# A change to a kernel

A Trainium2 kernel in Tile for eight cores. Each change is traced through the code before it is run; then its result is given, and at the end why.

## The inputs

From the reference program:

~~~python
D_MODEL = 1024
BATCH = 1
SEQ = 2048
DEPTH = 1
GRID_W = 64
CTX_LEN = 256
N_HEADS = 8
HEAD_DIM = 64
D_ATTN = N_HEADS * HEAD_DIM
D_HYENA = 512
HYENA_ORDER = 2
FILTER_HIDDEN = 64
POS_BANDS = 16
POS_FEATS = 1 + 2 * POS_BANDS
DECAY_TARGET = 1e-2
DECAY_FAST_PCT = 0.3
DECAY_SLOW_PCT = 1.5
D_FF = 2816
CONV_WIDTH = 3
WIN_ROWS = 8
WIN_COLS = 16
ROPE_BASE = 10000.0
RMS_EPS = 1e-6
N_BRANCHES = 2
N_MOD = 6
D_IN = 3 * D_ATTN + (HYENA_ORDER + 1) * D_HYENA + N_BRANCHES * D_MODEL
kernel_name = 'hybrid_na_hyena_convffn_dit_block'
~~~

The reference program's inputs, by name, type and shape, before any split over the cores:

~~~text
x: bfloat16 [1, 2048, 1024]
c: bfloat16 [1, 1024]
ctx: bfloat16 [1, 256, 1024]
c_ctx: bfloat16 [1024]
w_mod: bfloat16 [1, 1024, 6144]
b_mod: bfloat16 [1, 6144]
norm_mix_pre: bfloat16 [1, 1024]
norm_mix_post: bfloat16 [1, 1024]
norm_ffn_pre: bfloat16 [1, 1024]
norm_ffn_post: bfloat16 [1, 1024]
w_in: bfloat16 [1, 1024, 5120]
b_in: bfloat16 [1, 5120]
na_rpb: bfloat16 [1, 8, 15, 31]
hy_conv_w: bfloat16 [1, 3, 1536]
hy_conv_b: bfloat16 [1, 1536]
hy_filt_w1: bfloat16 [1, 33, 64]
hy_filt_b1: bfloat16 [1, 64]
hy_filt_w2: bfloat16 [1, 64, 64]
hy_filt_b2: bfloat16 [1, 64]
hy_filt_w3: bfloat16 [1, 64, 1024]
hy_filt_b3: bfloat16 [1, 1024]
hy_sin_freq: bfloat16 [1, 2, 64]
hy_decay: bfloat16 [1, 2, 512]
hy_skip: bfloat16 [1, 512]
w_o_na: bfloat16 [1, 512, 1024]
w_o_hy: bfloat16 [1, 512, 1024]
w_out: bfloat16 [1, 1024, 1024]
ffn_w_up: bfloat16 [1, 1024, 5632]
ffn_conv_w: bfloat16 [1, 3, 5632]
ffn_conv_b: bfloat16 [1, 5632]
ffn_w_down: bfloat16 [1, 2816, 1024]
~~~

## The kernel

This version passes the check below. Parts that the changes do not touch are left out, as marked.

~~~python
import math
import ml_dtypes
import numpy as np
import concourse.bass as bass
from concourse import mybir
from concourse.libnrt import PhysicalAddress, get_dma_mask_from_physical, logical_to_physical_core_id
BF = mybir.dt.bfloat16
F32 = mybir.dt.float32
AF = mybir.ActivationFunctionType
ALU = mybir.AluOpType
AX = mybir.AxisListType
NPBF = ml_dtypes.bfloat16
# ... lines 13 to 15 left out
T = 256
W = 290
# ... lines 18 to 27 left out
def _consts():
# ... lines 29 to 32 left out
    sq, pq, sk, pk = (np.zeros((128, 128)) for _ in range(4))
    for i in range(64):
        sq[i, i] = 1.0
# ... lines 36 to 88 left out
    fwd = np.stack([np.cos(th), -np.sin(th)], axis=2).astype(NPBF)
# ... lines 90 to 98 left out
    rope = np.stack([np.cos(ang), np.sin(ang)], axis=1)
    rope = np.concatenate([rope, rope], axis=0).astype(NPBF)
# ... lines 101 to 120 left out
    pair = np.zeros((128, 128), np.float32)
    for i in range(128):
        pair[i, i % 64] = 1.0
        pair[i, 64 + i % 64] = 1.0
# ... lines 125 to 132 stand in the diff
    items = sorted([(s, 0, n, x) for n, (s, x) in enumerate(zip(chain, _CHAIN))] + [(s, 1, n, ("gates", n)) for n, s in enumerate(gates)])
    plan = {}
# ... lines 135 to 142 stand in the diff
    C = _consts()
    dram = {k: nc.inline_tensor(v, name="cst_" + k) for k, v in C.items()}
    L = dict(_CONST_LAYOUT)
    out = outs[0]
    cst = tc.alloc_tile_pool(name="cst", bufs=1)
    w8p = tc.alloc_tile_pool(name="w8", bufs=4)
    act = tc.alloc_tile_pool(name="act", bufs=1)
    ps = tc.alloc_tile_pool(name="ps", bufs=1, space=bass.MemoryType.PSUM)
    drp = tc.alloc_tile_pool(name="drp", bufs=1, space=bass.MemoryType.DRAM)
    def mm_ps(name, dtype=F32, shape=None):
        return ps.tile(shape or [128, 512], dtype, name=name, tag="mm", bufs=4)
    def big_ps(name):
        return ps.tile([128, 1024], F32, name=name, tag="big", bufs=2)
# ... lines 156 to 158 left out
    V, S, G, PE = nc.vector, nc.scalar, nc.gpsimd, nc.tensor
# ... lines 160 to 166 left out
    rA, rB, rC = rAt[:], rBt[0:64], rCt[:]
# ... lines 168 to 182 left out
    def a2a(dst, src):
        exchange(dst, src, rearrange="R p S f -> S p R f")
    wt = act.tile([128, 512], BF, name="wt", tag="t1", bufs=4)
    V.memset(wt[:], 0.0)
    def warm(n, t=None):
        t = wt if t is None else t
        p = mm_ps("warm")
        for _ in range(n):
            PE.matmul(p[:], t[:, 0:128], t[:, 0:512], start=True, stop=True)
    RA_ = cst.tile([16, 128], BF, name="RA_", tag="ra")
    RB_ = cst.tile([120, 128], BF, name="RB_")
    def K(name, p0=0, p1=128):
        a, b = L[name]
        return cbt[p0:p1, a:b]
# ... lines 197 to 204 left out
    nc.scalar.dma_start(out=cbt[:, 0:256], in_=dram["cb"][:, 0:256])
    nc.scalar.dma_start(out=xh[1:33, :], in_=ins["ctx"][0])
    colf = cst.tile([128, 4], F32, name="colf")
    nc.scalar.dma_start(out=colf[:], in_=dram["colf"][:])
# ... lines 209 to 211 left out
    wma = act.tile([128, 8, 256], BF, name="wma", tag="FA")
# ... lines 213 to 217 left out
    def load_w(nm, o, parts=1, tag="w8"):
        t = w8p.tile([128, 8, 512], BF, name="w" + nm, tag=tag, bufs=2 if tag == "wx" else None)
        n = 512 // parts
        for h in range(parts):
            nc.sync.dma_start(out=t[:, :, n * h : n * h + n], in_=wi[:, :, 512 * o + n * h : 512 * o + n * h + n])
        wp[nm] = t
    wp["vh"] = w8p.tile([128, 8, 512], BF, name="wvh", tag="w8")
    def vh_half(h):
        nc.sync.dma_start(out=wp["vh"][:, :, 256 * h : 256 * h + 256], in_=wi[:, :, 2560 + 256 * h : 2816 + 256 * h])
    zft = act.tile([67, 1024], F32, name="zft", tag="f8a")
    zf = zft[:]
    nc.sync.dma_start(out=zf, in_=dram["zf"][:])
    nc.sync.dma_start(out=RB_[72:120], in_=rows(ins["b_mod"][0, :]))
    for i, nm in enumerate(("norm_mix_pre", "norm_mix_post", "norm_ffn_pre", "norm_ffn_post")):
        nc.sync.dma_start(out=RB_[40 + 8 * i : 48 + 8 * i], in_=rows(ins[nm][0, :]))
    nc.sync.dma_start(out=RB_[0:40], in_=rows(ins["b_in"][0]))
    ident = K("ident")
    ones = K("ones")
    epsc = colf[:, 3:4]
    w1s = cst.tile([67, 128], BF, name="w1s")
    w2s = cst.tile([128, 128], BF, name="w2s")
    w3s = cst.tile([128, 128], BF, name="w3s")
    w3a, w3x = (act.tile([128, 128], BF, name=n, tag="t1", bufs=4) for n in ("w3a", "w3x"))
    sfb = cst.tile([128, 2, 2, 64], BF, name="sfb")
    RC_ = cst.tile([16, 128], BF, name="RC_")
    RD_ = cst.tile([8, 128], BF, name="RD_")
    rp = cst.tile([15, 128], BF, name="rp", tag="rp")
    for t in (w1s, w2s, w3s, w3a, w3x, RC_, RD_, rp):
# ... lines 246 to 248 left out
    for l in range(2):
        nc.gpsimd.dma_start(out=sfb[:, l], in_=two(ins["hy_sin_freq"][0, l : l + 1, :]).broadcast_to([128, 2, 64]))
    for d in range(2):
        c0 = 64 * d
        nc.gpsimd.dma_start(out=w1s[33 * d : 33 * d + 33, c0 : c0 + 64], in_=ins["hy_filt_w1"][0])
    nc.gpsimd.dma_start(out=halves(w1s[66:67, :]), in_=two(ins["hy_filt_b1"][0:1, :]).broadcast_to([1, 2, 64]))
# ... lines 255 to 258 left out
    for d in range(2):
        c0 = 64 * d
# ... lines 261 to 268 left out
    bful = act.tile([128, 15, 64], BF, name="bful")
    bint = act.tile([128, 13, 64], BF, name="bint")
    bed = {i: act.tile([128, 12, 64], BF, name=f"bed{i}") for i in (0, 1, 14, 15)}
# ... lines 272 to 277 left out
    pt = mm_ps("pt", BF, [128, 1024])
# ... lines 279 to 305 left out
    pm = mm_ps("pm")
# ... lines 307 to 312 left out
    warm(1)
    for k in range(8):
        PE.matmul(pss[:, 0:W], ones, sqx[:, k, :], start=(k == 0), stop=(k == 7))
# ... lines 316 to 318 left out
    kr_ = act.tile([128, 2048], BF, name="krt", tag="a1")
    V.memset(kr_[0:64, :], 0.0)
    V.memset(rXt[64:128], 0.0)
    rst = act.tile([128, W], F32, name="rst")
    rsb = act.tile([128, W + 1], BF, name="rsb")
    S.activation(rst[:], pss[:, 0:W], AF.Ln, scale=1.0 / D, bias=epsc)
    S.activation(rsb[:, 1:291], rst[:], AF.Exp, scale=-0.5)
    V.tensor_copy(rsb[:, 0:1], rsb[:, 290:291])
    modA = act.tile([128, 16, 2], F32, name="modA")
    modB = act.tile([128, 32], F32, name="modB")
# ... lines 329 to 335 stand in the diff
    nc.gpsimd.dma_start(out=toe[:], in_=_rd(rpd, 0, [[1, 64], [128, 15], [1, 64]]))
    edge = cst.tile([128, 2], F32, name="edge")
    nc.gpsimd.dma_start(out=edge[:], in_=dram["edge"][bass.ds(gp, 1), :].broadcast_to([128, 2]))
    gate = drp.tile([128, 4], F32, name="gate")
# ... lines 340 to 347 stand in the diff
    nc.sync.dma_start(out=vbias[:], in_=ins["b_in"][0:1, 1024:1536].broadcast_to([128, 512]))
    R2 = cst.tile([128, 128], BF, name="R2", tag="rp")
    R3 = cst.tile([48, 128], BF, name="R3", tag="ra")
    fcw = ins["ffn_conv_w"][0].rearrange("t (a b) -> (t a) b", b=128)
    nc.sync.dma_start(out=R2[:], in_=fcw[0:128])
    nc.sync.dma_start(out=R3[0:4], in_=fcw[128:132])
    nc.sync.dma_start(out=R3[4:48], in_=ins["ffn_conv_b"][0].rearrange("(a b) -> a b", b=128))
# ... lines 355 to 361 stand in the diff
    gates_n = [0]
    def after(ap):
        t = drp.tile(list(ap.shape), BF, name=f"after{gates_n[0]}")
        gates_n[0] += 1
        nc.sync.dma_start(out=t[:], in_=ap)
# ... lines 367 to 372 left out
    def mlp_post(layer, n, p):
        sl = slice(n * 512, n * 512 + 512)
        rn = act.tile([128, 512], F32, name="rn", tag="rr", bufs=2)
        if layer == 0:
            V.tensor_scalar(rn[:], p, MAGIC, None, ALU.add)
        else:
            V.tensor_scalar(rn[:], p, b2c[:, 0:1], MAGIC, ALU.add, ALU.add)
        V.scalar_tensor_tensor(rn[:], rn[:], MAGIC, p, ALU.subtract, ALU.subtract)
        bias = b2c[:, 1:2] if layer else 0.0
        S.activation((h1 if layer == 0 else h2)[:, sl], rn[:], AF.Sin, scale=-SIN2PI, bias=bias)
    cols = cst.tile([128, 120], F32, name="cols")
    pt = mm_ps("pt2", BF, [128, 1024])
    PE.transpose(pt[:, 0:120], RB_[:], ident[0:120, 0:120])
    V.tensor_copy(cols[:], pt[:, 0:120])
    hT = act.tile([128, 8, W], BF, name="hT", tag="hT")
    pl1 = []
    def l1p(n):
        return pl1[n // 2][:, 512 * (n % 2) : 512 * (n % 2) + 512]
    def l1_mm(n):
        if n % 2 == 0:
            pl1.append(big_ps("pf1"))
        PE.matmul(l1p(n), w1f[:], zf[:, n * 512 : n * 512 + 512], start=True, stop=True)
    for n in range(2):
        l1_mm(n)
    warm(4)
    for k in range(8):
        V.tensor_tensor(hT[:, k, :], xT[:, k, 0:W], rsb[:, 0:W], ALU.mult)
    mall_v = mall[:].rearrange("p r (i j) -> p (r i) j", j=2)
    V.tensor_tensor(modA[:], mall_v, cols[:, 72:88].rearrange("p (i o) -> p i o", o=1).broadcast_to([128, 16, 2]), ALU.add)
    mc = act.tile([128, 7, 8], F32, name="mc")
    gpre = cols[:, 40:48]
    V.scalar_tensor_tensor(mc[:, 0], modA[:, 8:16, 0], 1.0, gpre, ALU.add, ALU.mult)
    V.scalar_tensor_tensor(mc[:, 1], modA[:, 8:16, 1], 1.0, gpre, ALU.add, ALU.mult)
    for k in range(8):
        if k % 3 == 2:
            S.activation(hT[:, k, 0:258], hT[:, k, 0:258], AF.Identity, scale=mc[:, 0, k : k + 1], bias=modA[:, k, 0:1])
        else:
# ... lines 410 to 418 stand in the diff
    V.tensor_scalar(qb[:], cols[:, 0:4], 0.125, None, ALU.mult)
    dbg("hT", hT)
    sA = act.tile([128, 8, T], BF, name="sA", tag="sA")
    sB = act.tile([64, 8, T], BF, name="sB", tag="sB")
    sC = act.tile([128, 8, T], BF, name="sC", tag="sC")
    sV = act.tile([128, 8, 2, 64], BF, name="sV", tag="xh")
    sX = act.tile([64, 8, 32], BF, name="sX")
    sU = act.tile([32, 8, 64], BF, name="sU")
    def proj(nm, bc, buf, p0, c1, m):
        p = mm_ps("pj")
        for k in range(8):
            PE.matmul(p[:, 1:c1], wp[nm][:, k, m * 128 : m * 128 + 128], hT[:, k, 1:c1], start=(k == 0), stop=(k == 7))
        proj_post(nm, bc, buf, p0, m, p)
    def proj_post(nm, bc, buf, p0, m, p):
        for h in range(2):
            s = 2 * m + h
            pin = slice(64 * h, 64 * h + 64)
            bias = (qb if nm == "q" else cols)[pin, bc + m : bc + m + 1]
            sc = 0.125 if nm == "q" else 1.0
            pairs = [(buf[p0 : p0 + 64, s, :], p[pin, 1:257])]
            if nm == "k":
                pairs.append((sX[:, s, :], p[pin, 258:W]))
            for o_, i_ in pairs:
                if m % 2 == 0:
                    S.activation(o_, i_, AF.Identity, bias=bias, scale=sc)
                elif nm == "q":
                    V.tensor_scalar(o_, i_, sc, bias, ALU.mult, ALU.add)
                else:
                    V.tensor_scalar(o_, i_, bias, None, ALU.add)
    pvb = big_ps("pvb")
    vps = [pvb[:, 0:512], mm_ps("pj"), pvb[:, 512:1024], mm_ps("pj")]
    for k in range(8):
        for m in range(4):
            PE.matmul(vps[m][:, 1:257], wp["vh"][:, k, m * 128 : m * 128 + 128], hT[:, k, 1:257], start=(k == 0), stop=(k == 7))
# ... lines 453 to 458 stand in the diff
        p = mm_ps("pf")
# ... lines 460 to 466 stand in the diff
            V.tensor_copy(colC[:], pt[:, 0:16])
            V.scalar_tensor_tensor(b2c[:, 0:1], colC[:, 11:12], 1.0 / (2 * math.pi), colC[:, 12:13], ALU.mult, ALU.mult)
            V.tensor_scalar(b2c[:, 1:2], b2c[:, 0:1], SIN2PI, None, ALU.mult)
# ... lines 470 to 475 stand in the diff
    def filt_ex(n):
        exs[n] = ex = act.tile([128, 512], F32, name="ex", tag="rr", bufs=2)
        S.activation(ex[:], iot[:], AF.Exp, scale=dec[:, 1:2], bias=dec[:, 2 + n : 3 + n])
    V.tensor_copy(w3x[64:128, 0:64], w3a[64:128, 0:64])
    V.tensor_copy(w3x[64:128, 64:128], w3s[64:128, 64:128])
    def filt_mm(n):
        sl, ex = slice(n * 512, n * 512 + 512), exs[n]
        p = big_ps("pf3")
        if n < 2:
            PE.matmul(p[:, 0:512], w3s[:], h2[:, sl], start=True, stop=True)
# ... lines 486 to 490 left out
        V.scalar_tensor_tensor(kk[:, sl], p[:, 0:512], colC[:, 8:9], ex[:], ALU.add, ALU.mult)
        if n == 0:
            V.memset(kk[64:128, 0:1], 0.0)
    def filt_abs(n):
# ... lines 495 to 517 stand in the diff
                V.scalar_tensor_tensor(dec[:, 2 + n : 3 + n], dec[:, 1:2], 512.0 * n, dec[:, 2:3], ALU.mult, ALU.add)
            filt_ex(0)
        elif m == 2:
            filt_mm(0)
# ... lines 522 to 526 left out
    kd = drp.tile([2, 64, 2048], BF, name="kd")
    kr = act.tile([128, 16, 128], BF, name="kr", tag="a4")
    def bias_full(a, b):
        p = big_ps("pbz")
        n = (b - a) * 64
        PE.matmul(p[:, 0:n], K("flip", 0, 64), toe[:, a:b, :], start=True, stop=True)
        V.tensor_tensor(
            bful[:, a:b, :],
            p[:, 0:n].rearrange("p (j c) -> p j c", c=64),
# ... lines 536 to 546 stand in the diff
            filt_ex(2)
            filt_abs(1)
        elif m == 1:
            filt_mm(2)
# ... lines 551 to 553 left out
            filt_abs(2)
            bias_full(0, 8)
        else:
            filt_abs(3)
# ... lines 558 to 583 stand in the diff
        V.reciprocal(ksum[:, 1:2], pks[:, 0:1])
        V.tensor_scalar(kb[:], kk[:], ksum[:, 1:2], None, ALU.mult)
# ... lines 586 to 604 stand in the diff
            )
        else:
            for k in range(8):
                for g in range(4):
                    PE.matmul(p[32 * g : 32 * g + 32, 0:128], hT[:, k, c0 : c0 + n], wp["v"][:, k, 128 * g : 128 * g + 128], start=(k == 0), stop=(k == 7))
            for g in range(4):
                V.tensor_tensor(
                    sU[:, 2 * g : 2 * g + 2, :], p[32 * g : 32 * g + 32, 0:128].rearrange("p (s c) -> p s c", s=2),
# ... lines 613 to 621 stand in the diff
        nc.sync.dma_start(out=vx[:, h, :], in_=_rd(rU, 64 * r0, [[64, 4], [512, 32], [1, 64]]))
# ... lines 623 to 676 stand in the diff
    load_w("g2", 8)
    load_w("g3", 9)
    dbg("zz", zz)
    def stage2(src, mats, k0, n, name):
        p = mm_ps(name)
        pv = p[:].rearrange("p (k s c) -> p k s c", k=4, s=2)
        for k in range(n):
            PE.matmul(pv[:, k], mats[:, k0 + k, 0, :], src[:, 1:3, k0 + k, :], start=True, stop=False)
            PE.matmul(pv[:, k], mats[:, k0 + k, 1, :], src[:, 0:2, k0 + k, :], start=False, stop=True)
        return pv
    HA = act.tile([128, 3, 17, 64], BF, name="HA", tag="FA")
    Hs = act.tile([128, 17, 2, 64], BF, name="Hs")
    def s1(g):
        p = mm_ps("pk1")
        for e in range(2):
            PE.matmul(p[:, 204 * e : 204 * e + 204], kr[:, g + e, :], K("s1k"), start=True, stop=True)
        dst_ = HA[:].rearrange("p a b c -> p (a b) c")[:, :, g * 4 : g * 4 + 8].rearrange("p m (e c) -> p e m c", e=2)
        src_ = p[:, 0:408].rearrange("p (e a c) -> p e a c", e=2, c=4)
        if g % 4 == 0:
            S.activation(dst_, src_, AF.Copy)
        else:
            V.tensor_copy(dst_, src_)
    def s2(k0):
        n = min(4, 17 - k0)
        pv = stage2(HA, fwd, k0, n, "pk2")
        if k0 % 8 == 0:
            S.activation(Hs[:, k0 : k0 + n], pv[:, 0:n], AF.Copy)
        else:
            V.tensor_copy(Hs[:, k0 : k0 + n], pv[:, 0:n])
    todo = {}
    def fill(slot):
        for name, *args in FILL.get(slot, ()):
            todo[name](*args)
    gt = act.tile([128, 16, 258], BF, name="gt", tag="f8a")
    def gates(j):
        p = mm_ps("pg")
        for k in range(8):
            PE.matmul(p[:, 0:258], wp[f"g{j // 4}"][:, k, (j % 4) * 128 : (j % 4) * 128 + 128], hT[:, k, 0:258], start=(k == 0), stop=(k == 7))
        S.activation(gt[:, j, :], p[:, 0:258], AF.Tanh, scale=0.5, bias=gbh[:, j : j + 1])
        V.tensor_scalar(gt[:, j, :], gt[:, j, :], 0.5, 0.5, ALU.mult, ALU.add)
    todo["gates"] = gates
    wov = []
    g2 = drp.tile([64, 8], BF, name="gate2")
    nc.sync.dma_start(out=g2[:], in_=kr_[64:128, 0:8])
    for h in range(2):
        t = w8p.tile([128, 4, D], BF, name="wov", tag="wx", bufs=2)
        for i, nm in enumerate(("w_o_na", "w_o_hy")):
            nc.sync.dma_start(out=t[64 * i : 64 * i + 64], in_=ins[nm][0].rearrange("(r p) n -> p r n", p=64)[:, 4 * h : 4 * h + 4, :])
        wov.append(t)
    wout = []
    for h in range(2):
        t = w8p.tile([128, 8, 512], BF, name="wout", tag="w8")
        nc.sync.dma_start(out=t[:], in_=w8v(ins["w_out"][0])[:, :, 512 * h : 512 * h + 512])
        wout.append(t)
    def mod_b():
        pm = mm_ps("pmb")
        for i in range(4):
            for k in range(8):
                PE.matmul(pm[:, i : i + 1], wmb[:, k, i * 128 : i * 128 + 128], ct[:, 0:1, k], start=(k == 0), stop=(k == 7))
# ... lines 736 to 741 left out
    V.tensor_copy(vm[64:128], vx[0:64, 0:1, :].broadcast_to([64, 12, 64]))
    YS = act.tile([128, 8, 258], BF, name="YS", tag="sq")
    V.memset(YS[:, 0, 0:1], 0.0)
    V.memset(YS[:, 7, 257:258], 0.0)
    st_ = {}
    def geom(i):
# ... lines 748 to 753 stand in the diff
        bt = (bint if inter else bed[i])[:].rearrange("p a b -> p (a b)")
        sp = big_ps("sp")
        q = slice(i * 128, i * 128 + 128)
        PE.matmul(sp[:, 0:512], flat["A"][:, q], kr_[:, k0 : k0 + 512], start=True, stop=True)
        if inter:
            PE.matmul(sp[:, 512:576], flat["A"][:, q], kr_[:, k0 + 512 : k0 + 576], start=True, stop=True)
        PE.matmul(sp[:, nn:tot], flat["A"][:, q], kc, start=True, stop=True)
        mx = act.tile([128, 4], F32, name="mx", bufs=3)
        pr = act.tile([128, 832], BF, name="pr", bufs=2)
        V.tensor_tensor_reduce(sp[:, 0:tot], sp[:, 0:tot], bt[:, 0:tot], 1.0, -3.0e38, ALU.add, ALU.max, mx[:, 3:4])
        V.tensor_scalar(mx[:, 0:1], mx[:, 3:4], -1.0, None, ALU.mult)
        st_[i] = (sp, mx, pr, tot)
    def soft(i):
        sp, mx, pr, tot = st_[i]
        S.activation(pr[:, 0:tot], sp[:, 0:tot], AF.Exp, bias=mx[:, 0:1], accum_out=mx[:, 1:2])
# ... lines 769 to 772 left out
    def chunks_of(i):
        inter, k0, nn = geom(i)
        c = [(c * 128, vs[:, k0 // 128 + c, :]) for c in range(4)]
# ... lines 776 to 788 left out
    def values(i):
        po = mm_ps("po")
# ... lines 791 to 795 left out
        for h in range(2):
            S.activation(YS[0:64, i // 2, 1 + 128 * h : 129 + 128 * h], po[64 * h : 64 * h + 64, 0:128], AF.Copy)
    za = []
    def z1(g):
        if not za:
            za.append(act.tile([128, 3, 17, 64], BF, name="ZA", tag="FA"))
        ZA = za[0]
        p = mm_ps("pz1")
        PE.matmul(p[:, 0:408], zr[:, g, :], K("s1z"), start=True, stop=True)
        o_ = ZA[:].rearrange("p a b c -> p (a b) c")[:, :, g * 8 : g * 8 + 8]
        i_ = p[:, 0:408].rearrange("p (a c) -> p a c", c=8)
        if g % 2:
            V.tensor_copy(o_, i_)
        else:
            S.activation(o_, i_, AF.Copy)
    YA = act.tile([128, 3, 17, 64], BF, name="YA", tag="f8b")
    def z2(k0):
        n = min(4, 17 - k0)
        pv = stage2(za[0], fwd, k0, n, "pz2")
        zs = act.tile([128, 4, 2, 64], BF, name="zs", tag="t1", bufs=4)
        S.activation(zs[:, 0:n], pv[:, 0:n], AF.Copy)
        t1 = act.tile([128, 4, 2, 64], BF, name="tz1", tag="t2", bufs=2)
        t2 = act.tile([128, 4, 2, 64], BF, name="t2", bufs=2)
        hr = Hs[:, k0 : k0 + n, 0:1, :].broadcast_to([128, n, 2, 64])
        hi = Hs[:, k0 : k0 + n, 1:2, :].broadcast_to([128, n, 2, 64])
        G.tensor_tensor(t1[:, 0:n], zs[:, 0:n], hr, ALU.mult)
        G.tensor_tensor(t2[:, 0:n], zs[:, 0:n], hi, ALU.mult)
        G.tensor_tensor(YA[:, 1, k0 : k0 + n, :], t1[:, 0:n, 0, :], t2[:, 0:n, 1, :], ALU.subtract)
        G.tensor_tensor(YA[:, 2, k0 : k0 + n, :], t1[:, 0:n, 1, :], t2[:, 0:n, 0, :], ALU.add)
        G.tensor_scalar(YA[:, 0, k0 : k0 + n, :], YA[:, 2, k0 : k0 + n, :], -1.0, None, ALU.mult)
    Bs = act.tile([128, 16, 32, 4], BF, name="Bs", tag="sA")
    Bv = Bs[:].rearrange("p g j c -> p j g c")
    def z3(k0):
        n = min(4, 17 - k0)
        pv = stage2(YA, inv, k0, n, "pz3")
        S.activation(Bv[:, k0 : k0 + n], pv[:, 0:n, 0, :].rearrange("p k (g c) -> p k g c", c=4), AF.Copy)
        a = 1 if k0 == 0 else 0
        if k0 < 16:
            V.tensor_copy(Bv[:, 16 + k0 + a : 16 + k0 + n], pv[:, a:n, 1, :].rearrange("p k (g c) -> p k g c", c=4))
    BT = act.tile([128, 16, 128], BF, name="BT", tag="a4")
    def z4(h):
        p = mm_ps("pbt", BF, [128, 1024])
        for g in range(8):
            gg = 8 * h + g
            PE.transpose(p[:, g * 128 : g * 128 + 128], Bs[:, gg].rearrange("p j c -> p (j c)"), ident)
# ... lines 841 to 847 stand in the diff
            n = (2 * q + h) * 4
            PE.matmul(p[64 * h : 64 * h + 64, :], K("e4"), BT[:, n : n + 4, :], start=True, stop=True)
        for h in range(2):
            n = (2 * q + h) * 4
            S.activation(y4[:, n : n + 4, :], p[64 * h : 64 * h + 64, :].rearrange("p (g m) -> p g m", g=4), AF.Copy)
    def z6():
        nc.sync.dma_start(out=_rd(yd, 0, [[128, 64], [4 * 2048, 16], [1, 128]]), in_=y4[:])
        nc.sync.dma_start(out=yc[64:128, :], in_=yd[:])
    def z7():
        V.tensor_tensor(
            YS[64:128, :, 1:257],
            yc[64:128, :].rearrange("p (s t) -> p s t", s=8),
            cC[64:128, :].rearrange("p (s t) -> p s t", s=8),
            ALU.mult,
        )
        halos(slice(64, 128))
        a2a(YR[64:128], YS[64:128])
    def halos(p):
        V.tensor_copy(YS[p, 1:8, 0], YS[p, 0:7, 256])
        V.tensor_copy(YS[p, 0:7, 257], YS[p, 1:8, 1])
    mcb = act.tile([128, 8], BF, name="mcb")
    def mods():
        V.tensor_tensor(modB[:], mallB[:].rearrange("p r i -> p (r i)"), cols[:, 88:120], ALU.add)
        V.tensor_tensor(mc[:, 2], modB[:, 0:8], cols[:, 48:56], ALU.mult)
        V.scalar_tensor_tensor(mc[:, 3], modB[:, 16:24], 1.0, cols[:, 56:64], ALU.add, ALU.mult)
        V.tensor_tensor(mc[:, 4], modB[:, 24:32], cols[:, 64:72], ALU.mult)
        V.tensor_copy(mcb[:], mc[:, 4])
# ... lines 875 to 881 stand in the diff
        if i < 16:
            scores(i)
        fill((i, 0))
        if i >= 2:
# ... lines 886 to 893 left out
    halos(slice(0, 64))
    a2a(YR[0:64], YS[0:64])
    mid.__exit__(None, None, None)
    dbg("YR", YR)
    TOKS = [(0, 2, 0), (64, 2, 512), (128, 2, 1024), (192, 4, 1536), (224, 4, 1792)]
    GR = {}
    for N, tag in ((2, "zr"), (4, "rV")):
        M, per = 128 // N, 8 // N
        GR[N] = act.tile([128, 128 * per], BF, name=f"GR{N}", tag=tag)
        p = mm_ps("pgr")
        for k in range(8):
            g, o = k // per, k % per * 128
            PE.matmul(p[M * g : M * g + M, o : o + 128], mcb[:, k : k + 1].broadcast_to([128, M]), ident, start=True, stop=True)
# ... lines 907 to 910 left out
    def load_up(c):
        wu = w8p.tile([128, 8, 2, 256], BF, name="wu", tag="wx" if c in (2, 3, 8, 9) else "w8", bufs=2 if c in (2, 3, 8, 9) else None)
# ... lines 913 to 925 left out
    def merge_k(k):
        pa, pb = mm_ps("pa"), mm_ps("pb")
        for r in range(8):
            PE.matmul(pa[:, 0:NH], wov[r // 4][0:64, r % 4, k * 128 : k * 128 + 128], YR[0:64, r, :], start=(r == 0), stop=(r == 7))
            PE.matmul(pb[:, 0:NH], wov[r // 4][64:128, r % 4, k * 128 : k * 128 + 128], YR[64:128, r, :], start=(r == 0), stop=(r == 7))
        m1 = act.tile([128, 2, NH], BF, name="m1", tag="t2", bufs=2)
        V.tensor_tensor(m1[:, 0, :], pa[:, 0:NH], gt[:, k, :], ALU.mult)
        V.tensor_tensor(m1[:, 1, :], pb[:, 0:NH], gt[:, 8 + k, :], ALU.mult)
        V.tensor_tensor(mT[:, k, :], m1[:, 0, :], m1[:, 1, :], ALU.add)
    def wout_mm(p, j, k):
        PE.matmul(p, wout[j // 4][:, k, (j % 4) * 128 : (j % 4) * 128 + 128], mT[:, k, :], start=(k == 0), stop=(k == 7))
    wu0 = load_up(0)
    wus = act.tile([128, 8, 2, 256], BF, name="wus", tag="f8b")
    wub = act.tile([128, 4], F32, name="wub")
    shb = act.tile([128, 8], BF, name="shb")
    V.tensor_copy(shb[:], modB[:, 8:16])
    def shift_mm():
        p = mm_ps("pwb")
# ... lines 944 to 947 left out
    def scale_w(k):
        S.activation(wus[:, k], wu0[:, k], AF.Copy, scale=mc[:, 3, k : k + 1])
# ... lines 950 to 959 left out
    sq = act.tile([128, 8, W], BF, name="sq2", tag="sq")
    oT = act.tile([128, 8, NH], BF, name="oT", tag="a3")
    pss = mm_ps("pss2")
# ... lines 963 to 989 left out
    sq = act.tile([128, 8, W], BF, name="sq3", tag="sq")
# ... lines 991 to 1020 left out
    rinv = act.tile([128, NH], F32, name="rinv", tag="t2", bufs=2)
    S.activation(rinv[:], rst2[0][:, 0:NH], AF.Exp, scale=0.5)
    rbe = act.tile([128, NH], BF, name="rbe", tag="t2", bufs=2)
    G.tensor_copy(rbe[:], rb[:, 0:NH])
    G.tensor_tensor(rbe[:, 0:258:257], rbe[:, 0:258:257], edge[:], ALU.mult)
    h2T = act.tile([128, 8, NH], BF, name="h2T", tag="hT")
    def shift(k):
        if k in (2, 4, 6):
            S.activation(h2T[:, k, :], h2T[:, k, :], AF.Identity, scale=mc[:, 3, k : k + 1], bias=modB[:, 8 + k : 9 + k])
        else:
            V.tensor_scalar(h2T[:, k, :], h2T[:, k, :], mc[:, 3, k : k + 1], modB[:, 8 + k : 9 + k], ALU.mult, ALU.add)
# ... lines 1032 to 1038 left out
            shift(k - 1)
        if k >= 2:
            ends(k - 2)
    S.preload_act_table_set("gelu_apprx_tanh_and_others")
    us = act.tile([128, 4, NH], F32, name="us", tag="a3")
# ... lines 1044 to 1049 stand in the diff
    for k in range(8):
        for i, t in enumerate(tiles1):
            h, v = i // 2, i % 2
            PE.matmul(t[:, 0:NH], wu1[:, k, v, h * 128 : h * 128 + 128], h2T[:, k, :], start=(k == 0), stop=(k == 7))
    ggs = [act.tile([128, 8, T], BF, name="gg", tag="r" + n) for n in "BCA"]
    gg = lambda j: ggs[j // 8][:, j % 8, :]
    held = []
    def up_post(ps2, jt):
        col = lambda v, t: fcol[:, 44 * t + jt + 22 * v : 44 * t + jt + 22 * v + 1]
        u1 = [act.tile([128, T], F32, name="u1", tag="t1", bufs=4) for _ in range(2)]
        u2 = [act.tile([128, T], BF, name="u2", bufs=4) for _ in range(2)]
        for v, p in enumerate(ps2):
            S.activation(u1[v][:], p[:, 1:257], AF.Identity, scale=col(v, 1), bias=col(v, 3))
        gelu()
        for v, p in enumerate(ps2):
            V.scalar_tensor_tensor(u1[v][:], p[:, 0:256], col(v, 0), u1[v][:], ALU.mult, ALU.add)
        for v, p in enumerate(ps2):
            V.scalar_tensor_tensor(u2[v][:], p[:, 2:258], col(v, 2), u1[v][:], ALU.mult, ALU.add)
# ... lines 1068 to 1130 left out
    with tc.collective(replica_groups=RG, sems=len(TOKS), shared_outs=[t[:] for t in allo]) as cc2:
        def row_done(b, acc, t0, st):
            t_0, N, c0 = TOKS[b]
# ... lines 1134 to 1143 left out
        for b, (t_0, N, c0) in enumerate(TOKS):
# ... lines 1145 to 1155 left out
            t0 = act.tile([128, 512], BF, name="t0", tag="t1", bufs=4)
# ... lines 1157 to 1161 left out
        for arm in tc.SwitchCoreId([mybir.EngineType.Pool, mybir.EngineType.SP]):
# ... lines 1163 to 1165 left out
            for sem, (dst_, src_, _) in zip(cc2.sems, pieces):
# ... lines 1167 to 1170 left out
            if rank == 0:
                senders = [logical_to_physical_core_id(arm.logical + i, arm.node_id_4) for i in range(8)]
                inc = sum(get_dma_mask_from_physical(i, first).bit_count() for i in senders)
                for sem, (dst_, _, stores) in zip(cc2.sems, pieces):
# ... lines 1175 to 1180 left out
def _rd(t, off, ap):
    a = t[:]
    return bass.AP(tensor=a.tensor, offset=a.offset + off, ap=ap)
~~~

## The check

Each version is built for the chip and then run in the instruction-level simulator with its race detector on. The run must end, and the outputs must be finite and agree with the reference within bounds. A version can fail by a data race, a semaphore race, a deadlock, NaN or inf, wrong values, a read of memory that it has not written, or a refusal by the build. The simulator fills memory that was never written with NaN and refuses most reads of bytes that still belong to an earlier tile. Tile gives a tile its slot at its first write; tiles of one tag take their slots in the order in which the code first writes them, while other ready work may be reordered; a deadlock over slots is found when the kernel is built. The race detector takes semaphore waits and drains, with what follows from them, as order. Queue order serves between TensorE's matmuls and transposes, except in the row-tile case below; on another engine it does not order a compute instruction's write after an earlier compute instruction's read, whatever the distance. It also counts as data races, when nothing orders them, two engines on one PSUM bank and 32-partition quadrant, reads included; two matmuls from different row tiles of one tiling mode into one bank and quadrant; and two Pool instructions in which different Q7 cores both read or both write the same 16 partitions, the cores being counted from each operand's start partition. A wait on an engine's compute instruction covers its earlier compute instructions. Most reads of SBUF or PSUM bytes last written under another tensor's name are refused, padding included.

## Change 1, to the kernel above

~~~diff
--- before.py
+++ after.py
@@ -125,8 +125,9 @@
     return dict(cb=cb, fwd=fwd, inv=inv, rope=rope, zf=zf, edge=edge, colf=colf, pair=pair, quad=np.tile(np.eye(32, dtype=np.float32), (4, 4)))
 _CHAIN = (
     [("s1", g) for g in range(0, 16, 2)] + [("s2", k) for k in range(0, 17, 4)]
-    + [("z1", g) for g in range(8)] + [("z2", k) for k in range(0, 17, 4)] + [("edges",), ("modb",)] + [("z3", k) for k in range(0, 17, 4)]
-    + [("z4", 0), ("z4", 1), ("z5", 0), ("z5", 1), ("z6",), ("mods",), ("z7",)]
+    + [("z1", g) for g in range(8)] + [("z2", k) for k in range(0, 17, 4)]
+    + [("xp", m) for m in range(4)] + [("edges",), ("modb",)] + [("z3", k) for k in range(0, 17, 4)]
+    + [("x0", 0), ("x0", 2), ("z4", 0), ("z4", 1), ("z5", 0), ("z5", 1), ("z6",), ("mods",), ("z7",)]
 )
 _SLOTS = ["mid", "hs", "pre"] + [(i, h) for i in range(18) for h in range(2)] + ["post"]
 def _fill(chain, gates):
@@ -135,8 +136,8 @@
     for s, _, _, x in items:
         plan.setdefault(_SLOTS[s], []).append(x)
     return plan
-CH = [0, 0, 0, 0, 0, 0, 0, 0, 1, 1, 1, 1, 1, 4, 4, 6, 7, 8, 8, 8, 8, 10, 13, 14, 17, 17, 17, 17, 18, 20, 24, 24, 24, 26, 27, 29, 30, 30, 31, 37]
-GA = [0, 7, 13, 17, 18, 18, 21, 21, 22, 29, 31, 33, 34, 37, 38, 39]
+CH = [3, 3, 5, 5, 6, 7, 7, 8, 9, 9, 9, 10, 10, 8, 9, 10, 11, 11, 12, 12, 13, 13, 14, 15, 16, 17, 14, 16, 19, 21, 23, 25, 18, 20, 22, 24, 27, 25, 27, 28, 29, 30, 31, 31, 33, 37]
+GA = [2, 4, 6, 8, 10, 12, 14, 16, 18, 20, 22, 26, 30, 34, 38, 39]
 FILL = _fill(CH, GA)
 def kernel(tc, ins, outs):
     nc = tc.nc
@@ -329,7 +330,7 @@
     rpd = drp.tile([15, 128], BF, name="rpd")
     nc.gpsimd.dma_start(out=rpd[:], in_=rp[:])
     cw, cbv = ins["hy_conv_w"], ins["hy_conv_b"]
-    for r, lo, c0 in ((0, 1024, 0), (0, 0, 64), (4, 512, 0)):
+    for r, lo, c0 in ((0, 1024, 0), (0, 512, 64), (4, 0, 0)):
         nc.gpsimd.dma_start(out=RD_[r : r + 3, c0 : c0 + 64], in_=cw[0, :, bass.ds(gp * 64 + lo, 64)])
         nc.gpsimd.dma_start(out=RD_[r + 3 : r + 4, c0 : c0 + 64], in_=cbv[0:1, bass.ds(gp * 64 + lo, 64)])
     toe = cst.tile([64, 15, 64], BF, name="toe")
@@ -340,8 +341,7 @@
     nc.sync.dma_start(out=gate[:], in_=msend[:])
     vh_half(0)
     vh_half(1)
-    load_w("x0", 3, 2)
-    load_w("x1", 4)
+    load_w("x1", 4, 2)
     pair = cst.tile([128, 128], F32, name="pair")
     nc.sync.dma_start(out=pair[:], in_=dram["pair"][:])
     vbias = cst.tile([128, 512], BF, name="vbias")
@@ -355,7 +355,6 @@
     nc.sync.dma_start(out=cbt[:, 256:ncb], in_=dram["cb"][:, 256:ncb])
     load_w("q", 0)
     load_w("k", 1, tag="wx")
-    load_w("v", 2, tag="wx")
     ci = act.tile([128, 2, 17, 2, 128], BF, name="ci", tag="ci")
     fwd, inv = ci[:, 0], ci[:, 1]
     rope = act.tile([128, 2, 2048], BF, name="rope", tag="f8b")
@@ -410,9 +409,6 @@
             V.tensor_scalar(hT[:, k, 0:258], hT[:, k, 0:258], mc[:, 0, k : k + 1], modA[:, k, 0:1], ALU.mult, ALU.add)
     for n in range(2):
         mlp_post(0, n, l1p(n))
-    hc = hT[:, :, 258:W]
-    G.tensor_tensor(hc, hc, mc[:, 1].rearrange("p (k o) -> p k o", o=1).broadcast_to([128, 8, W - 258]), ALU.mult)
-    G.tensor_tensor(hc, hc, modA[:, 0:8, 1:2].broadcast_to([128, 8, W - 258]), ALU.add)
     gbh = act.tile([128, 16], F32, name="gbh")
     V.tensor_scalar(gbh[:], cols[:, 24:40], 0.5, None, ALU.mult)
     qb = act.tile([128, 4], F32, name="qb")
@@ -453,6 +449,9 @@
     w2f = act.tile([128, 128], F32, name="w2f")
     for m in range(4):
         proj_post("vh", 20, sC, 0, m, vps[m])
+    hc = hT[:, :, 258:W]
+    V.tensor_tensor(hc, hc, mc[:, 1].rearrange("p (k o) -> p k o", o=1).broadcast_to([128, 8, W - 258]), ALU.mult)
+    V.tensor_tensor(hc, hc, modA[:, 0:8, 1:2].broadcast_to([128, 8, W - 258]), ALU.add)
     V.scalar_tensor_tensor(w2f[:], w2s[:], 1.0 / (2 * math.pi), sfb[:, 1].rearrange("p a b -> p (a b)"), ALU.mult, ALU.mult)
     colC = cst.tile([128, 16], F32, name="colC")
     def mlp(n):
@@ -460,7 +459,7 @@
         PE.matmul(p[:], w2f[:], h1[:, n * 512 : n * 512 + 512], start=True, stop=True)
         mlp_post(1, n, p[:])
     for m in range(4):
-        proj("x0", 12, sC, 64, 257, m)
+        proj("x1", 16, sC, 64, 257, m)
         if m == 0:
             pt = mm_ps("pt3", BF, [128, 1024])
             PE.transpose(pt[:, 0:16], RC_[:], ident[0:16, 0:16])
@@ -470,6 +469,9 @@
         if m >= 2:
             mlp(m - 2)
     a2a(rC, sC[:])
+    after(sC[64:128, 7, 0:8])
+    load_w("v", 2, tag="wx")
+    nc.sync.dma_start(out=rope[:], in_=dram["rope"][:])
     kk = act.tile([128, 2048], BF, name="kk", tag="cC")
     ksum = act.tile([128, 8], F32, name="ksum")
     exs = {}
@@ -495,23 +497,23 @@
         sl = slice(n * 512, n * 512 + 512)
         ab = act.tile([128, 512], BF, name="ab", tag="t2", bufs=2)
         S.activation(ab[:], kk[:, sl], AF.Abs, accum_out=ksum[:, 2 + n : 3 + n])
-    for m in range(4):
-        proj("x1", 16, sB, 0, 257, m)
-        if m == 0:
-            after(sB[:, 0, 0:8])
-            nc.sync.dma_start(out=rope[:], in_=dram["rope"][:])
-    a2a(rB, sB[:])
     dec = act.tile([128, 8], F32, name="dec")
+    colD = cst.tile([128, 8], F32, name="colD")
+    pt = mm_ps("pt5", BF, [128, 1024])
+    PE.transpose(pt[:, 0:8], RD_[:], ident[0:8, 0:8])
+    V.tensor_copy(colD[:], pt[:, 0:8])
+    dg = act.tile([128, 3, 128], BF, name="dg")
+    for j in range(3):
+        G.tensor_scalar(dg[:, j, :], ident, colD[:, j : j + 1], None, ALU.mult)
+    dgb = act.tile([64, 3, 64], BF, name="dgb")
+    for j in range(3):
+        G.tensor_scalar(dgb[:, j, :], ident[0:64, 0:64], colD[0:64, 4 + j : 5 + j], None, ALU.mult)
     for m in range(4):
         proj("q", 0, sA, 0, 257, m)
         if m == 0:
-            after(sA[0:64, 0, 0:8])
-            nc.sync.dma_start(out=fwd, in_=dram["fwd"][:])
-            wmb = w8p.tile([128, 8, 512], BF, name="wmb", tag="w8")
-            load_w("g0", 6)
             S.preload_act_table_set("exp_and_others")
-            S.activation(dec[:, 0:1], colC[:, 9:10], AF.Abs)
         if m == 1:
+            V.scalar_tensor_tensor(dec[:, 0:1], colC[:, 9:10], -1.0, colC[:, 9:10], ALU.mult, ALU.max)
             V.tensor_tensor(dec[:, 1:2], dec[:, 0:1], colf[:, 1:2], ALU.mult)
             V.tensor_tensor(dec[:, 2:3], dec[:, 0:1], colf[:, 2:3], ALU.mult)
             for n in range(1, 4):
@@ -536,11 +538,11 @@
             K("colmask").rearrange("p (o c) -> p o c", o=1).broadcast_to([128, b - a, 64]),
             ALU.add,
         )
-    def bias_edge(i):
+    def bias_edge(i, copy=lambda o_, i_: S.activation(o_, i_, AF.Copy)):
         for h in range(2):
             r = 2 * i + h
             o = 7 - r if i < 2 else 31 - r
-            S.activation(bed[i][64 * h : 64 * h + 64, 0:8, :], bful[64 * h : 64 * h + 64, o : o + 8, :], AF.Copy)
+            copy(bed[i][64 * h : 64 * h + 64, 0:8, :], bful[64 * h : 64 * h + 64, o : o + 8, :])
     for m in range(4):
         proj("k", 4, sA, 64, W, m)
         if m == 0:
@@ -558,26 +560,9 @@
             bias_full(8, 15)
     a2a(rA, sA[:])
     a2a(rX, sX[:])
+    after(sX[:, 7, 0:8])
+    load_w("g0", 6)
     V.tensor_reduce(ksum[:, 0:1], ksum[:, 2:6], AX.X, ALU.add)
-    fcol = act.tile([128, 176], F32, name="fcol")
-    p = mm_ps("pfc", BF, [128, 1024])
-    PE.transpose(p[:, 0:128], R2[:], ident)
-    PE.transpose(p[:, 128:176], R3[:], ident[0:48, 0:48])
-    V.tensor_copy(fcol[:], p[:, 0:176])
-    colD = cst.tile([128, 8], F32, name="colD")
-    pt = mm_ps("pt5", BF, [128, 1024])
-    PE.transpose(pt[:, 0:8], RD_[:], ident[0:8, 0:8])
-    S.activation(colD[:], pt[:, 0:8], AF.Copy)
-    dg = act.tile([128, 3, 128], BF, name="dg")
-    for j in range(3):
-        S.activation(dg[:, j, :], ident, AF.Copy, scale=colD[:, j : j + 1])
-    dgb = act.tile([64, 3, 64], BF, name="dgb")
-    for j in range(3):
-        S.activation(dgb[:, j, :], ident[0:64, 0:64], AF.Copy, scale=colD[0:64, 4 + j : 5 + j])
-    for i in (0, 1):
-        bias_edge(i)
-    S.activation(bint[0:64, 0:8, :], bful[0:64, 3:11, :], AF.Copy)
-    S.activation(bint[64:128, 1:9, :], bful[64:128, 3:11, :], AF.Copy)
     def norm_filter():
         pks = big_ps("pks")
         PE.matmul(pks[:, 0:1], pair[:], ksum[:, 0:1], start=True, stop=True)
@@ -586,19 +571,62 @@
         V.scalar_tensor_tensor(kb[0:64, 0:1], kk[0:64, 0:1], ksum[0:64, 1:2], colC[0:64, 10:11], ALU.mult, ALU.add)
         nc.gpsimd.dma_start(out=kd[:].rearrange("d c t -> (d c) t"), in_=kb[:])
     flat = {n: t.rearrange("p r t -> p (r t)") for n, t in (("A", rA), ("B", rB), ("C", rC))}
+    zz = act.tile([64, 2048], BF, name="zz", tag="FA")
+    cC = act.tile([128, 2048], BF, name="cCt", tag="sC")
+    def conv(taps, p, u, n):
+        t0 = n * 512
+        for j, o in ((1, 0), (0, -1), (2, 1)):
+            a = 1 if n == 0 and j == 0 else 0
+            b = 511 if n == 3 and j == 2 else 512
+            yield lambda j=j, o=o, a=a, b=b: PE.matmul(
+                p[:, a:b], taps[:, j, :], u[:, t0 + a + o : t0 + b + o], start=(j == 1), stop=(j == 2)
+            )
+    def conv_c(n):
+        p = mm_ps("pcv")
+        for f in conv(dg, p[:], flat["C"], n):
+            f()
+        sl = slice(512 * n, 512 * n + 512)
+        S.activation(cC[0:64, sl], p[0:64, :], AF.Identity, bias=colD[0:64, 3:4])
+        V.scalar_tensor_tensor(zz[:, sl], p[64:128, :], colD[64:128, 3:4], cC[0:64, sl], ALU.add, ALU.mult)
+    for n in range(4):
+        conv_c(n)
+        if n == 0:
+            norm_filter()
+    zd = drp.tile([64, 2048], BF, name="zd")
+    nc.sync.dma_start(out=zd[:], in_=zz[:])
+    for d in range(2):
+        nc.sync.dma_start(out=kr[64 * d : 64 * d + 64], in_=_rd(kd, d * 64 * 2048, [[128, 64], [4 * 2048, 16], [1, 128]]))
+    zr = act.tile([128, 8, 128], BF, name="zr", tag="zr")
+    nc.sync.dma_start(out=zr[:], in_=_rd(zd, 0, [[128, 128], [8 * 2048, 8], [1, 128]]))
     rts = {}
     def rotate_in(n):
         sl = slice(n * 512, n * 512 + 512)
         rts[n] = rt = act.tile([128, 2, 512], BF, name="rt", tag="rr", bufs=2)
         V.tensor_tensor(rt[:, 0, :], flat["A"][:, sl], rope[:, 0, sl], ALU.mult)
         V.tensor_tensor(rt[:, 1, :], flat["A"][:, sl], rope[:, 1, sl], ALU.mult)
+    def rotate(n):
+        sl, rt = slice(n * 512, n * 512 + 512), rts[n]
+        p = mm_ps("prt")
+        for c, (qw, kw) in enumerate((("sq", "sk"), ("pq", "pk"))):
+            for h, nm in ((64, qw), (0, kw)):
+                PE.matmul(p[h : h + 64, :], K(nm)[:, 0:64], rt[:, c, :], start=(c == 0), stop=(c == 1))
+        S.activation(flat["A"][64:128, sl], p[64:128, :], AF.Copy)
+        S.activation(kr_[64:128, sl], p[0:64, :], AF.Copy)
+    def conv_b(n):
+        p = mm_ps("pcb")
+        for fs in zip(*(conv(dgb, p[64 * h : 64 * h + 64, :], flat["B"], n + h) for h in range(2))):
+            for f in fs:
+                f()
+        for h in range(2):
+            sl = slice(512 * (n + h), 512 * (n + h) + 512)
+            S.activation(cC[64:128, sl], p[64 * h : 64 * h + 64, :], AF.Identity, bias=colD[0:64, 7:8])
+    for n in range(2):
+        rotate_in(n)
     for a, (c0, n) in enumerate(((258, 32), (1, 128), (129, 128))):
         p = mm_ps("pjv")
         if a:
             for k in range(8):
                 PE.matmul(p[:], hT[:, k, c0 : c0 + n], wp["v"][:, k, :], start=(k == 0), stop=(k == 7))
-                if a == 1 and k == 1:
-                    norm_filter()
             V.tensor_tensor(
                 sV[:, :, a - 1, :], p[:].rearrange("p (s c) -> p s c", s=8),
                 vbias[:].rearrange("p (s c) -> p s c", s=8), ALU.add,
@@ -613,9 +641,20 @@
                     vbias[32 * g : 32 * g + 32, 128 * g : 128 * g + 128].rearrange("p (s c) -> p s c", s=2), ALU.add,
                 )
             a2a(rU[:], sU[:])
+            for i in (0, 1):
+                bias_edge(i, G.tensor_copy)
+            G.tensor_copy(bint[0:64, 0:8, :], bful[0:64, 3:11, :])
+            G.tensor_copy(bint[64:128, 1:9, :], bful[64:128, 3:11, :])
+        rotate(a)
+        if a < 2:
+            rotate_in(a + 2)
+    rotate(3)
+    fcol = act.tile([128, 176], F32, name="fcol")
+    p = mm_ps("pfc", BF, [128, 1024])
+    PE.transpose(p[:, 0:128], R2[:], ident)
+    PE.transpose(p[:, 128:176], R3[:], ident[0:48, 0:48])
+    V.tensor_copy(fcol[:], p[:, 0:176])
     exchange(rV[:].rearrange("p r a c -> p r (a c)"), sV[:].rearrange("p r a c -> p r (a c)"), rearrange="R p S f -> S p R f")
-    for d in range(2):
-        nc.gpsimd.dma_start(out=kr[64 * d : 64 * d + 64], in_=_rd(kd, d * 64 * 2048, [[128, 64], [4 * 2048, 16], [1, 128]]))
     vx = act.tile([128, 4, 64], BF, name="vx")
     V.memset(vx[0:64, 3, :], 0.0)
     for h, r0 in enumerate((0, 4, 2)):
@@ -623,54 +662,10 @@
     nc.sync.dma_start(out=vx[64:128, 3, :], in_=_rd(rU, 64 * 6, [[64, 2], [512, 32], [1, 64]]))
     w8v = lambda src: src.rearrange("(k p) n -> p k n", p=128)
     kc = rXt[:].rearrange("p r t -> p (r t)")
-    def rotate(n):
-        sl, rt = slice(n * 512, n * 512 + 512), rts[n]
-        p = mm_ps("prt")
-        for c, (qw, kw) in enumerate((("sq", "sk"), ("pq", "pk"))):
-            for h, nm in ((64, qw), (0, kw)):
-                PE.matmul(p[h : h + 64, :], K(nm)[:, 0:64], rt[:, c, :], start=(c == 0), stop=(c == 1))
-        S.activation(flat["A"][64:128, sl], p[64:128, :], AF.Copy)
-        S.activation(kr_[64:128, sl], p[0:64, :], AF.Copy)
-    cC = act.tile([128, 2048], BF, name="cCt", tag="cC")
-    def conv(taps, p, u, n):
-        t0 = n * 512
-        for j, o in ((1, 0), (0, -1), (2, 1)):
-            a = 1 if n == 0 and j == 0 else 0
-            b = 511 if n == 3 and j == 2 else 512
-            yield lambda j=j, o=o, a=a, b=b: PE.matmul(
-                p[:, a:b], taps[:, j, :], u[:, t0 + a + o : t0 + b + o], start=(j == 1), stop=(j == 2)
-            )
-    def conv_c(n):
-        p = mm_ps("pcv")
-        for f in conv(dg, p[:], flat["C"], n):
-            f()
-        S.activation(cC[:, 512 * n : 512 * n + 512], p[:], AF.Identity, bias=colD[:, 3:4])
-    zz = act.tile([64, 2048], BF, name="zz", tag="sB")
-    def conv_b(n):
-        p = mm_ps("pcb")
-        for fs in zip(*(conv(dgb, p[64 * h : 64 * h + 64, :], flat["B"], n + h) for h in range(2))):
-            for f in fs:
-                f()
-        for h in range(2):
-            sl = slice(512 * (n + h), 512 * (n + h) + 512)
-            V.scalar_tensor_tensor(zz[:, sl], p[64 * h : 64 * h + 64, :], colD[0:64, 7:8], cC[0:64, sl], ALU.add, ALU.mult)
-    for n in range(2):
-        rotate_in(n)
-    conv_c(0)
-    conv_c(1)
-    conv_b(0)
-    for n in range(2):
-        rotate(n)
-        rotate_in(n + 2)
-        conv_c(n + 2)
-    conv_b(2)
-    for n in range(2, 4):
-        rotate(n)
-    zd = drp.tile([64, 2048], BF, name="zd")
-    nc.gpsimd.dma_start(out=zd[:], in_=zz[:])
-    zr = act.tile([128, 8, 128], BF, name="zr", tag="zr")
-    nc.gpsimd.dma_start(out=zr[:], in_=_rd(zd, 0, [[128, 128], [8 * 2048, 8], [1, 128]]))
     after(zr[:, 0, 0:8])
+    nc.sync.dma_start(out=fwd, in_=dram["fwd"][:])
+    load_w("x0", 3)
+    wmb = w8p.tile([128, 8, 512], BF, name="wmb", tag="w8")
     load_w("g1", 7)
     nc.sync.dma_start(out=wmb[:], in_=wmv[:, :, bass.ds(pid * 512 + 2048, 512)])
     nc.sync.dma_start(out=inv, in_=dram["inv"][:])
@@ -748,6 +743,10 @@
         inter = 2 <= i <= 13
         k0 = 128 * (i - 2) if inter else (0 if i < 2 else 1536)
         return inter, k0, 576 if inter else 512
+    def xp(m):
+        proj("x0", 12, sB, 0, 257, m)
+        if m == 3:
+            a2a(rB, sB[:])
     def scores(i):
         inter, k0, nn = geom(i)
         tot = nn + 256
@@ -841,7 +840,7 @@
         V.tensor_copy(BT[:, 8 * h : 8 * h + 8, :], p[:].rearrange("p (g m) -> p g m", g=8))
     y4 = act.tile([64, 16, 128], BF, name="y4", tag="sB")
     yd = drp.tile([64, 2048], BF, name="yd")
-    yc = act.tile([128, 2048], BF, name="yc", tag="sC")
+    yc = act.tile([128, 2048], BF, name="yc", tag="cC")
     def z5(q):
         p = mm_ps("py4")
         for h in range(2):
@@ -875,7 +874,7 @@
     def edges():
         for i in (14, 15):
             bias_edge(i)
-    todo.update(s1=s1, s2=s2, z1=z1, z2=z2, z3=z3, z4=z4, z5=z5, z6=z6, z7=z7, edges=edges, modb=mod_b, mods=mods)
+    todo.update(xp=xp, x0=conv_b, s1=s1, s2=s2, z1=z1, z2=z2, z3=z3, z4=z4, z5=z5, z6=z6, z7=z7, edges=edges, modb=mod_b, mods=mods)
     for slot in _SLOTS[0:3]:
         fill(slot)
     for i in range(18):
@@ -1044,6 +1043,7 @@
     for i, t in enumerate(tiles0):
         V.scalar_tensor_tensor(us[:, i, :], rinv[:], wub[:, i : i + 1], t[:, 0:NH], ALU.mult, ALU.add)
         G.tensor_tensor(us[:, i, :], us[:, i, :], rbe[:], ALU.mult)
+    after(YS[0:64, 7, 249:257])
     wu1 = load_up(1)
     pu2 = big_ps("pu2")
     tiles1 = [mm_ps("pu"), mm_ps("pu"), pu2[:, 0:512], pu2[:, 512:1024]]
~~~

### Trace

1. Hunks in order.
- `_CHAIN` gains four `xp` and two `x0`; `CH` and `GA` get new slots.
- `RD_` taps: x1 beside vh in rows 0 to 3, x0 in rows 4 to 7.
- Loads of x0, v, rope, fwd, g0 and the tile of wmb move (tags w8, wx, f8b, ci).
- `hc` moves from `G` to `V`; `proj("x1")` fills `sC[64:128]`; x0 goes to `sB` inside `xp`.
- `colD`, `dg`, `dgb` move early, onto `V` and `G`; `dec` uses max instead of Abs.
- `bias_edge` for i = 0, 1 and the `bint` copies go to `G`.
- `zz` moves to tag FA, `cC` to tag sC, `yc` to tag cC.
- `conv_c` now writes `cC[0:64]` and `zz`; `conv_b` writes `cC[64:128]`.
- `zd`, `zr`, `kr` DMAs move to SP.
- `after(YS[0:64, 7, 249:257])` is added before `load_up(1)`.

2. Do the lists agree? The chain has 8+5+8+5+4+2+5+2+2+2+1+1+1 = 46 entries. The new `CH` has 8+5+8+5+4+2+5+2+4+3 = 46. `GA` has 16. No item is lost by `zip`.

3. Is each producer ahead of its consumer in slot order?
- `s1` runs in slots 3 to 8, `s2` in 9 and 10.
- `z1` runs in 8 to 13. `z2(0)` is in slot 13 after `z1(7)`, since n decides inside a slot.
- `z3(0)` is in 18, after `z2(16)` in 17.
- `xp(3)` is in 21, `conv_b(0)` in 25, `conv_b(2)` in 27, `z7` in 37.
Every consumer follows its producer.

4. ZA and HA share tag FA with one slot, yet `z1(0)` stands in slot 8 and the last `s2` in slot 10. Can this lock? ZA's first write waits for the last read of HA. Meanwhile stuck `pz1` tiles hold "mm" banks. In code order the "mm" tiles are: `z1(0)` (stuck), `pg`, three `pk2`, `z1(1)` (stuck), `pp`, then `s2(12)` and `s2(16)`. Two of four banks stay stuck and two rotate, so `s2(16)` completes, HA is freed and ZA starts. Other ready work may pass the blocked copy, so no cycle remains.

5. The w8 tag has four slots, first written in the order vh, x1, q, g0, x0, g1, wmb, g2, g3, wout, wout. x0 takes the slot of a finished projection; g2 needs another release, at the latest g0 after slot 8; g3 can take g1's slot after 16 or x0's after 21. Each user of those weights needs nothing queued on SP behind the load it unblocks. On wx, `v` follows `k` and the `wov` tiles follow both. No cycle.

6. Tags of the moved tiles. `zz` follows `wma` in FA and is read by the `zd` DMA before HA's first write in slot 3. `cC` follows `sC`, whose readers are `a2a(rC, sC[:])` and `after`. `yc` follows `kk`, consumed by `norm_filter`. `y4` follows `sB`, read by `a2a(rB, sB[:])` in slot 21, and `z5` starts in slot 30. These close.

7. `after(YS[...])` stands after `sq2` and `sq3`, which share tag "sq" with YS. Does that read stale bytes or lock? YS is released only after all its accessors, and this DMA is one of them. Its input is ready after `halos(slice(0, 64))`, and it needs nothing from `sq2`. It can go out on SP first, and `sq2` then gets the slot. The printed lines show no cycle; lines 367 to 372 are left out.

8. Values. `RD_` now gives columns 0 to 3 as v on partitions 0 to 63 (lo 1024) and x1 on 64 to 127 (lo 512), with x0 in columns 4 to 7 (lo 0). `sC` holds vh and x1 likewise. `zz` = conv(x1) times conv(vh), and `z7` multiplies by conv(x0) in `cC[64:128]`. The product is the former one. In `dec`, max(-x, x) is |x|. `hc` is still scaled before `proj("k")` reads up to W.

9. Rotation: `rotate_in` 0 and 1 come first; trip a=0 does `rotate(0)`, `rotate_in(2)`; a=1 does `rotate(1)`, `rotate_in(3)`; a=2 does `rotate(2)`; then `rotate(3)`. Two "rr" buffers suffice.

10. Pool neighbours. `G.tensor_copy(bint[64:128, 1:9, :], ...)` and the h=1 edge copies start at partition 64, so counted from there cores 0 to 3 touch 64 to 127. `dg` started at 0, with cores 4 to 7 on those partitions. Is there order between them? One path exists: `conv_c(0)` waits on `dg`, `zz` waits on it, `kb` follows on VectorE, and the Pool DMA of `kd` waits on `kb`. In code order the copies come after that DMA. A scheduler that lifts the copies earlier would lose this path. The later `z2` Pool work is reached through scores, soft and `zs`, hence ordered.

11. Operands of the new line in `conv_c`: `V.scalar_tensor_tensor(zz[:, sl], p[64:128, :], colD[64:128, 3:4], cC[0:64, sl], ALU.add, ALU.mult)`. The inputs are `p` in PSUM at partition 64, the pointer scalar `colD` in SBUF at 64, and `cC` in SBUF at 0. Only one tensor comes from PSUM, so that rule holds. The two SBUF inputs start at 64 and 0. The Trainium skill's VectorE page says that the back end compares the SBUF start partitions of a `scalar_tensor_tensor`, pointer scalar included, and refuses with NCC_IBIR297 when they differ. Its exception covers a scalar in PSUM; `colD` is `cst.tile`, SBUF. The removed form used `colD[0:64, 7:8]` with `cC[0:64, sl]`, both at 0. All four trips n=0..3 have the mismatch. This one stays open.

12. `conv_b`, h=1: ScalarE reads `p[64:128]` with bias `colD[0:64, 7:8]`. ScalarE is not in that list, and the PSUM quadrants of the two halves differ. No objection found.

13. Weighing. Tags, order and arithmetic close. The Pool copies follow `dg` by step 10's path in code order. The mixed start partitions in `conv_c` are present on every schedule and would be met in the build, before any run. Tile does order VectorE instructions with inputs in different quadrants, which hints that such operands may sometimes build, so doubt remains. The forecast is a refusal by the build at `conv_c`'s `scalar_tensor_tensor`.

Verdict before the run: the build refuses it (chance of passing: 40 in 100).

### Result

The version deadlocked.

~~~text
concourse.bass_interp.DeadlockException: Deadlock detected!
Tile ZA_997 (needed by I-1000, InstActivation from kernel.py::809) is waiting for a slot of tag 'FA' of pool 'act' (bufs=1); all of that tag's slots are held by HA_866.
Tile pk2_1040 (needed by I-1041, InstMatmult from kernel.py::679) is waiting for a slot of tag 'mm' of pool 'ps' (bufs=4); all of that tag's slots are held by pg_1001, pk2_1020, pk2_1030, pz1_998.
Tile wg3_864 (needed by I-865, InstDMACopy from kernel.py::223) is waiting for a slot of tag 'w8' of pool 'w8' (bufs=4); all of that tag's slots are held by wg1_858, wg2_862, wmb_857, wx0_855.
If the tiles on a line above must be live at the same time, raise bufs= for their tag or give some of them another tag.
Core 0, ins I-870, InstDMACopy from kernel.py::715 deadlocked waiting for instruction I-865, InstDMACopy from kernel.py::223 to start in instruction I-870
Core 0, ins I-872, InstDMACopy from kernel.py::719 deadlocked waiting for instruction I-870, InstDMACopy from kernel.py::715 to start in instruction I-872
Core 0, ins I-873, InstDMACopy from kernel.py::719 deadlocked waiting for instruction I-872, InstDMACopy from kernel.py::719 to start in instruction I-873
Core 0, ins I-875, InstDMACopy from kernel.py::719 deadlocked waiting for instruction I-872, InstDMACopy from kernel.py::719 to start in instruction I-875
Core 0, ins I-878, InstDMACopy from kernel.py::724 deadlocked waiting for instruction I-876, InstDMACopy from kernel.py::719 to start in instruction I-878
Core 0, ins I-878, InstDMACopy from kernel.py::724 deadlocked waiting for instruction I-865, InstDMACopy from kernel.py::223 to start in instruction I-878
Core 0, ins I-880, InstDMACopy from kernel.py::724 deadlocked waiting for instruction I-878, InstDMACopy from kernels/tile_own_b
~~~

## Trying a fix

The message says that ZA_997, first written by I-1000 at line 809 (`z1(0)`), waits for FA, held by HA_866, and that pk2_1040 waits for mm, held by pz1_998, pg_1001, pk2_1020 and pk2_1030. The new `CH` puts `z1(0)` in slot 8 and the five `s2` in 9, 9, 9, 10, 10. HA is free only after `s2(16)`. The copy of `z1(0)`, the Tanh of `gates(3)` and the copy of `s2(0)` are all ScalarE's; the latter two stay behind the blocked first. `s2(4)` is likely held through `Hs`, first written by `s2(0)`. So `s2(8)` gets no bank. wg3_864 is downstream: wg1_858 needs the later gates. The message is cut. The repair must place every `z1` after `s2(16)`: slot 10 does, by n, without lengthening HA's life.

~~~diff
--- before.py
+++ after.py
@@ -137,5 +137,5 @@
         plan.setdefault(_SLOTS[s], []).append(x)
     return plan
-CH = [3, 3, 5, 5, 6, 7, 7, 8, 9, 9, 9, 10, 10, 8, 9, 10, 11, 11, 12, 12, 13, 13, 14, 15, 16, 17, 14, 16, 19, 21, 23, 25, 18, 20, 22, 24, 27, 25, 27, 28, 29, 30, 31, 31, 33, 37]
+CH = [3, 3, 5, 5, 6, 7, 7, 8, 9, 9, 9, 10, 10, 10, 10, 10, 11, 11, 12, 12, 13, 13, 14, 15, 16, 17, 14, 16, 19, 21, 23, 25, 18, 20, 22, 24, 27, 25, 27, 28, 29, 30, 31, 31, 33, 37]
 GA = [2, 4, 6, 8, 10, 12, 14, 16, 18, 20, 22, 26, 30, 34, 38, 39]
 FILL = _fill(CH, GA)
~~~

Within slot 10 the order becomes `s2(12)`, `s2(16)`, then `z1` 0 to 2, so HA's last reader precedes ZA's first write, and no stuck `pz1` holds a bank. The list keeps 46 entries, and g3 gets g1's slot after slot 16. Three risks may have been hidden: the Pool copies at partition 64 against `dg`, the mixed start partitions in `conv_c`, and SP order around `after(YS[0:64, 7, 249:257])`. They leave it somewhat better than even. Chance of passing: 62 in 100.

The patched version passed the check.

The run confirms that `z1` after `s2(16)` frees `HA` and hides no second fault in this schedule; the patched version was not run on a chip. The patch cures the fault for the check and gives up only `z1(0)` and `z1(1)` in slots 8 and 9. "The repair must place every `z1` after `s2(16)`" is too strong: a tag of its own for `ZA`, space allowing, is another repair. The `Hs` path stays unproven.

## Why change 1 failed

A tag with one slot serves its tiles in code order. The next tile's first write must therefore not stand ahead of a reader of the old tile that needs something queued behind that write. Here that something was an "mm" slot, and the slot list decides the order.

For `s2(4)` the printed lines offer a plainer path than `Hs`: likely program order on VectorE. Its `V.tensor_copy` follows gates(3)'s `V.tensor_scalar` on `gt`, which needs the Tanh that stands behind `z1(0)`'s copy. The message supports order per engine: `I-870`, which touches no `g3` bytes, waits for `I-865` to start.

Before the change `s2` was all in slot 1 and `z1` began in slot 4, so `HA` had no reader left when `ZA` was first written.

On a chip. The build stops while the instructions are being ordered, so no program exists and nothing reaches a chip.

The trace in hindsight. Step 4 met the exact place and dropped it: "Two of four banks stay stuck and two rotate, so `s2(16)` completes". It took any ready copy to pass the blocked one and did not list engines: `z1(0)`, gates and `s2(0)` all drain through `S.activation`. The third `pk2` already finds no slot; `z1(1)` never came into it. Step 3 compared each producer with its consumer and left out tag reuse.

Step 13's "Tags, order and arithmetic close" rested on step 4 and was false for tags and order. The refusal forecast from step 11 did not come: the patched version keeps those operands in `conv_c` and passes the check. That shows that the build for the chip did not refuse them here. Step 10's Pool copies stand in it too, and no race was reported.

To carry over. When a schedule list is reordered, check each tag for a tile whose first write now precedes, in code order, the last read of the tile whose slot it needs (the previous one where the tag has one slot), and follow each engine's instructions behind the blocked write before assuming that shared PSUM slots still drain.
